# A change to a kernel

A Trainium2 kernel in raw Bass. Each change is traced through the code before it is run; then its result is given, and at the end why.

## The inputs

From the reference program:

~~~python
D_MODEL = 1024
BATCH = 1
SEQ = 512
DEPTH = 2
MEM_LEN = 256
N_BRANCH = 4
CHUNK = 64
EPS = 1e-6
MLSTM_HEADS = 4
MLSTM_HD = D_MODEL // (N_BRANCH * MLSTM_HEADS)
MLSTM_W = MLSTM_HEADS * MLSTM_HD
CONV_WIDTH = 4
GLA_HEADS = 4
GLA_DK = D_MODEL // (2 * N_BRANCH * GLA_HEADS)
GLA_DV = D_MODEL // (N_BRANCH * GLA_HEADS)
GLA_QK_W = GLA_HEADS * GLA_DK
GLA_V_W = GLA_HEADS * GLA_DV
GLA_RANK = 16
GLA_TAU = 16.0
S5_GROUP = 16
S5_GROUPS = D_MODEL // (N_BRANCH * S5_GROUP)
S5_W = S5_GROUPS * S5_GROUP
S5_STATE = 64
S5_DT_MIN = 0.001
S5_DT_MAX = 0.1
HGRN_HEADS = 4
HGRN_DK = D_MODEL // (N_BRANCH * HGRN_HEADS)
HGRN_W = HGRN_HEADS * HGRN_DK
XATTN_HEADS = 4
XATTN_HD = D_MODEL // XATTN_HEADS
MLP_HIDDEN = 4 * D_MODEL
MIX_SPLIT_WIDTHS = (
    MLSTM_W, MLSTM_W, MLSTM_W, MLSTM_HEADS, MLSTM_HEADS, MLSTM_W,
    GLA_QK_W, GLA_QK_W, GLA_V_W, GLA_RANK, GLA_V_W,
    S5_W,
    HGRN_W, HGRN_W, HGRN_W, HGRN_W,
    N_BRANCH * D_MODEL,
)
~~~

The reference program's inputs, by name, type and shape:

~~~text
x: float32 [1, 512, 1024]
mem: float32 [1, 256, 1024]
norm_mix: float32 [2, 1024]
w_in: float32 [2, 1024, 7192]
mlstm_conv_w: float32 [2, 4, 512]
mlstm_conv_b: float32 [2, 512]
mlstm_i_bias: float32 [2, 4]
mlstm_f_bias: float32 [2, 4]
mlstm_norm: float32 [2, 256]
gla_w_a2: float32 [2, 16, 128]
gla_b_a: float32 [2, 128]
gla_norm: float32 [2, 256]
s5_lam_re: float32 [2, 16, 64]
s5_lam_im: float32 [2, 16, 64]
s5_b_re: float32 [2, 16, 64, 16]
s5_b_im: float32 [2, 16, 64, 16]
s5_c_re: float32 [2, 16, 16, 64]
s5_c_im: float32 [2, 16, 16, 64]
s5_d: float32 [2, 16, 16]
s5_log_step: float32 [2, 16]
s5_w_glu: float32 [2, 256, 512]
s5_b_glu: float32 [2, 512]
hgrn_lb_logits: float32 [2, 256]
hgrn_norm: float32 [2, 256]
w_branch: float32 [2, 4, 256, 1024]
w_out: float32 [2, 1024, 1024]
norm_xattn: float32 [2, 1024]
norm_mem: float32 [2, 1024]
xattn_w_q: float32 [2, 1024, 1024]
xattn_w_kv: float32 [2, 1024, 2048]
xattn_w_o: float32 [2, 1024, 1024]
norm_mlp: float32 [2, 1024]
mlp_w1: float32 [2, 1024, 4096]
mlp_w2: float32 [2, 4096, 1024]
norm_final: float32 [1024]
~~~

## The kernel

This version passes the check below. Parts that the changes do not touch are left out, as marked.

~~~python
from contextlib import ExitStack
import numpy as np
import concourse.bass as bass
from concourse import mybir
F32 = mybir.dt.float32
F32R = mybir.dt.float32r
I32 = mybir.dt.int32
ALU = mybir.AluOpType
ACT = mybir.ActivationFunctionType
P = 128
D = 1024
KC = D // P
SEQ = 512
DEPTH = 2
MEM = 256
CH = 64
NCH = SEQ // CH
TT = SEQ // P
EPS = 1e-6
HD = 64
GDK = 32
RANK = 16
S5_T = 4
S5_N = SEQ // S5_T
S5_TILES = 8
HIDDEN = 4 * D
BW = 256
# ... lines 28 to 30 left out
PI = float(np.pi)
COL = {}
# ... lines 33 to 39 left out
PROW = {}
_at = 0
for _name, _n in (("norm_mix", 8), ("norm_xattn", 8), ("norm_mem", 8), ("norm_mlp", 8), ("mlstm_conv_w", 16),
                  ("mlstm_conv_b", 4), ("mlstm_norm", 2), ("gla_norm", 2), ("hgrn_norm", 2), ("s5_d", 2),
                  ("gla_b_a", 1), ("s5_b_glu", 4), ("lb0", 2), ("lb1", 2), ("s5_lam_re", 8), ("s5_lam_im", 8),
                  ("norm_final", 8), ("if_bias", 1), ("step", 8), ("hg_c0", 2), ("hg_c1", 2)):
    PROW[_name] = _at
    _at += _n
NROW = _at
# ... lines 49 to 55 stand in the diff
LEVELS = [0, 32, 16, 8, 4, 2, 1]
def shape_constants():
    c = np.zeros((P, NCONST), np.float32)
    def put(name, a):
        at, n = CCOL[name]
        c[:a.shape[0], at:at + n] = a
    r = np.arange(P)
    put("ident", np.eye(P, dtype=np.float32))
    put("head_mean", (r[:, None] // HD == r[None, :] // HD).astype(np.float32) / HD)
    put("mean", np.full((P, P), 1.0 / D, np.float32))
    put("ones", np.ones((P, 64), np.float32))
    t = np.arange(CH)
    put("neg", np.where(r[:, None] % CH <= t[None, :], 0.0, NEG).astype(np.float32))
    put("reset", np.broadcast_to((np.arange(SEQ) % CH != 0).astype(np.float32), (P, SEQ)))
    pair = np.zeros((4, 2, P), np.float32)
    head = np.zeros((4, 4, 64), np.float32)
# ... lines 72 to 74 left out
    both = np.zeros((P, 2, 256), np.float32)
# ... lines 76 to 78 left out
    put("pair_sel", both.reshape(P, 512))
    four = np.zeros((4, 32, 256), np.float32)
    four[:, 0:4] = head.reshape(4, 256)
    put("head_sel", four.reshape(P, 256))
    put("parity", np.stack([(r // 16) % 2 == 0, (r // 16) % 2 == 1], 1).astype(np.float32))
    pick = np.zeros((P, 36), np.float32)
    for g in range(4):
        for h in range(4):
# ... lines 87 to 92 stand in the diff
    for n, w in enumerate(LEVELS):
        if w == 0:
            m[:, n] = s == tt
        else:
            m[:, n] = (s // (2 * w) == tt // (2 * w)) & (s % (2 * w) < w) & (tt % (2 * w) >= w)
    return c, m.reshape(P, -1)
def block_order():
    order = [(n, "full") for n in ("r_i", "g_v", "r_f", "r_q", "g_qk", "g_r", "r_g", "gate3_0", "m_q", "m_k", "m_v", "m_o",
                                   "branch3_0", "gate3_1", "branch3_1", "gate3_2", "branch3_2", "gate3_3", "branch3_3", "s_u")]
    order += [(f"{what}1_{c}", "full") for c in range(4) for what in ("gate", "branch")]
# ... lines 103 to 116 left out
UNIT, UNITS = {}, []
# ... lines 118 to 127 left out
def is_last(u):
    name, part = UNITS[u]
    return part == units_of(name) - 1
ALL_UNITS = DEPTH * NUNIT
# ... lines 132 to 134 left out
PER_LAYER = dict(
# ... lines 136 to 140 left out
    hg_gate_in=4, hg_kq_ready=1, s5_sin_in=2, th_ready=38, values_ready=10, gl_kq_ready=2, gl_gate_in=3, narrow_in=32, narrow_vector=2, narrow_tensor=3,
    hg_exp=8, hg_kt_ready=2, mlstm_cin_ready=4, s5_sin_ready=1, head_squares=6, head_factors=12, y_hi=8, gl_exp=8,
    mlstm_mth_ready=4, mlstm_a1=2, gl_kt_ready=1, s5_u_ready=2, mlstm_stack_ready=5, mlstm_rows_split=4, mlstm_rows_out=5,
    mlstm_mex_ready=1, mlstm_mbd_ready=1, s5_xp_zero=2, s5_ct_ready=2, s5_bt_ready=4, s5_sq=2, s5_tanh=2,
# ... lines 145 to 151 stand in the diff
    attn_mx_ready=4, attn_p_ready=16, attn_osplit_ready=8, up_squared=32, up_ready=32, unscaled_hi=8,
    unscaled_ready=8)
def build(nc, ins, out):
    (x, mem, norm_mix, w_in, mlstm_conv_w, mlstm_conv_b, mlstm_i_bias, mlstm_f_bias, mlstm_norm, gla_w_a2, gla_b_a,
# ... lines 156 to 158 left out
    mem_scratch = nc.dram_tensor("mem_scratch", (P, KC * MEM), F32, kind="Internal").ap()
    ctx = ExitStack()
    with ctx:
        def sb(name, shape, dt=F32):
            return ctx.enter_context(nc.sbuf_tensor(name, shape, dt))
        X = sb("x_t", [P, KC, SEQ])
        Hhi = sb("h_hi", [P, KC, SEQ], F32R)
        Hlo = sb("h_lo", [P, KC, SEQ], F32R)
        merged_at = nc.sbuf_base
        MG = sb("merged", [P, KC, SEQ])
        MG_R = nc.alloc_sbuf_tensor_at("merged_split", [P, KC, SEQ], F32R, offset=merged_at)
# ... lines 170 to 174 left out
        YR = sb("work", [P, 8 + 33, 512])
# ... lines 176 to 178 left out
        KTlo = nc.alloc_sbuf_tensor_at("keys_lo", [P, KC, MEM], F32R, offset=phases_at)
        GROWS = nc.alloc_sbuf_tensor_at("gate_rows", [P, 2048], F32R, offset=phases_at)
        AROWS, BROWS = GROWS[:, 0:512], GROWS[:, 512:768]
        head_sel = GROWS[:, 768:1280].rearrange("p (h a m) -> p h a m", h=4, a=2)
        pair_sel = GROWS[:, 1280:1792].rearrange("p (n j m) -> p n j m", n=2, j=2)
        TH = sb("gate_t", [P, 2, SEQ])
        CO = sb("consts_sb", [P, NCONST])
        LM = sb("masks_sb", [P, len(LEVELS), CH], I32)
        PTA = sb("params_all", [P, DEPTH, NROW])
# ... lines 188 to 191 left out
        R = lambda a, n=1: YR[:, 8 + a:8 + a + n, :]
        flat = lambda ap: ap.rearrange("p a b -> p (a b)")
        LP = R(25)[0:36, 0, :]
        NW = R(31)[:, 0, 0:192].rearrange("p (k c) -> p k c", k=KC)
        NWS = R(31)[:, 0, 256:512].rearrange("p (k c) -> p k c", k=KC)
        NT = R(30)[:, 0, :]
        Rf = lambda a, n: flat(R(a, n))
        def const(name):
            at, n = CCOL[name]
            return CO[:, at:at + n]
        ident, head_mean, mean_w = const("ident"), const("head_mean"), const("mean")
        ones64, neg_mask, reset = const("ones"), const("neg"), const("reset")
        parity = const("parity")
        now = [0]
        col = lambda name, n=0, ahead=0: PTA[:, now[0] + ahead, PROW[name] + n:PROW[name] + n + 1]
        colr = lambda name, n, parts: PTA[parts, now[0], PROW[name] + n:PROW[name] + n + 1]
        def of_layer(s, count):
            return s, count + now[0] * PER_LAYER[s.name]
        def psum_set(name):
            n = now[0] * NBLOCK + BLOCK[name]
            return n % 2, n // 2
# ... lines 213 to 219 stand in the diff
            shape[axis] = n
            return a.to_broadcast(shape)
        def sem(name):
            return ctx.enter_context(nc.semaphore(name))
# ... lines 224 to 239 left out
        nw_in, narrow_v, narrow_pe = sem("narrow_in"), sem("narrow_vector"), sem("narrow_tensor")
        y_act, y_hi, y_ready = sem("y_act"), sem("y_hi"), sem("y_ready")
        mg_ready, mghi_ready, mgs_ready = sem("mg_ready"), sem("mghi_ready"), sem("mg_split_ready")
        x_ready = sem("x_ready")
        values_ready = sem("values_ready")
        VALUES_AT = {"hg": 4, "gl": 8, "mlstm": 10}
        class Mixer:
            def __init__(self, pre, tiles, dk, q, k, v, g, gr, e, xx, att, kt, state, o, sq, gscale, oscale, norm):
                self.pre, self.J, self.dk, self.gscale, self.oscale, self.norm = pre, tiles, dk, gscale, oscale, norm
                self.W = tiles * SEQ
                self.Q, self.K, self.Gc = Rf(q, tiles), Rf(k, tiles), Rf(g, tiles)
                self.V = Rf(v, 2).rearrange("p (t c) -> p t c", t=TT)
                self.GR = R(gr, 2)
                self.E = [Rf(e + tiles * i, tiles) for i in range(2)]
                self.X = [Rf(xx + tiles * i, tiles) for i in range(2)]
                self.att = Rf(att, 2)
                self.KT = Rf(kt, tiles).rearrange("p (t c) -> p t c", t=TT)
                self.per = P // dk
                self.S = Rf(state, 2)[:, :tiles * 7 * HD].rearrange("p (j c v) -> p j c v", j=tiles, c=7)
# ... lines 259 to 261 left out
                self.d_ready, self.e_ready, self.x_ready = sem(pre + "_diff"), sem(pre + "_exp"), sem(pre + "_x")
                self.lev_done, self.picked = sem(pre + "_scores"), sem(pre + "_picked")
                self.within, self.kd_ready = sem(pre + "_within_chunks"), sem(pre + "_kdecay_ready")
                self.kt_done, self.kt_ready = sem(pre + "_kt_done"), sem(pre + "_kt_ready")
                self.kv_done, self.s_ready = sem(pre + "_kv_done"), sem(pre + "_state_ready")
                self.o_done = sem(pre + "_o_done")
            def score_bank(self, level, h):
# ... lines 269 to 278 stand in the diff
        MONES = R(4)[:, 0, 64:128]
        WORK = YR[:, :, :].rearrange("p a b -> p (a b)")
        def ones_and_values(rows, t, h):
            one, v = 512 * (8 + 4) + 64, 512 * (8 + 5) + t * BW + HD * h
            return WORK[rows, one:2 * v - one].rearrange("p (a s) -> p a s", a=2)[:, :, 0:64]
        MQK = [R(a)[:, 0, :] for a in (9, 0, 1, 2)]
        MTHG = [R(16 + j)[:, 0, :] for j in range(4)]
        MBD = Rf(14, 4).rearrange("p (h t s) -> p h t s", h=4, t=TT)
        MATT = Rf(18, 2).rearrange("p (b c) -> p b c", b=2)
        MKT = Rf(20, 2).rearrange("p (t j b v) -> p t j b v", t=TT, j=2, b=2)
        MS = [Rf(a, 2)[:, 0:7 * 128].rearrange("p (c v) -> p c v", c=7) for a in (22, 28)]
# ... lines 290 to 292 left out
        MAW = Rf(32, 1)[:, 0:256].rearrange("p (t c) -> p t c", t=TT)
# ... lines 294 to 298 left out
        XP = Rf(0, 4).rearrange("p (r t u c) -> p r u t c", r=2, u=S5_T, t=8)
        CL = Rf(0, 4).rearrange("p (r j t c) -> p r j t c", r=2, j=S5_T, t=8)
        BT = Rf(8, 4).rearrange("p (t r s) -> p t r s", t=8, r=2)
        U4 = YR[:, 5:7, :].rearrange("p a b -> p (a b)").rearrange("p (t n) -> p t n", t=8)
        KST = Rf(16, 2).rearrange("p (j t c) -> p j t c", j=S5_T, t=8)
        SW = [Rf(20 + 2 * n, 2).rearrange("p (t n) -> p t n", t=8) for n in range(2)]
        TB = [PHASES[:, 1024 * n:1024 * n + 1024].rearrange("p (t n) -> p t n", t=8) for n in range(2)]
        SZ = [Rf(4, 2), Rf(6, 2)]
        ST = [Rf(12, 2), Rf(14, 2), Rf(18, 2)]
        SX = [Rf(28 + 2 * n, 2).rearrange("p (t n) -> p t n", t=8) for n in range(2)]
        UU = R(26, 2)
        T4 = [Rf(20, 2), Rf(28, 2)]
        GATE_AHEAD = {(2, 1): R(10, 2), (2, 2): R(12, 2), (0, 1): R(30, 2)}
        WGLU = Rf(8, 2).rearrange("p (k c) -> p k c", k=2)
# ... lines 313 to 317 left out
        s_names = ("prm", "sin_in", "sin_ready", "xp_zero", "xp_ready", "cp_ready", "ct_done", "ct_ready", "bt_done", "bt_ready", "kk_done", "kk_ready",
                   "cl_ready", "u_ready", "w_done", "u4_in", "x_ready", "y_done", "wglu_in", "ys_ready", "sq", "poly", "tanh",
# ... lines 320 to 323 left out
        MBASE = Rf(28, 4).rearrange("p (k m) -> p k m", k=KC)
        MMhi = YS_R[:, 28:32, :].rearrange("p a b -> p (a b)").rearrange("p (k m) -> p k m", k=KC)
        MMlo = YS_R[:, 32:36, :].rearrange("p a b -> p (a b)").rearrange("p (k m) -> p k m", k=KC)
        MMX = Rf(16, 4).rearrange("p (k m) -> p k m", k=KC)
        KThi = YS_R[:, 36:40, :].rearrange("p a b -> p (a b)").rearrange("p (k m) -> p k m", k=KC)
# ... lines 329 to 331 left out
        PB = [Rf(0, 2).rearrange("p (t m) -> p t m", t=TT), Rf(2, 2).rearrange("p (t m) -> p t m", t=TT)]
# ... lines 333 to 345 left out
        FB = [G[(DEPTH * NBLOCK - 2) % 2], G[(DEPTH * NBLOCK - 1) % 2], M[0:2], M[2:4]]
# ... lines 347 to 352 left out
        block = ctx.enter_context(nc.Block())
        def chained(eng, chain):
            count = {}
            def do(ins, s=None):
                s = chain if s is None else s
                count[s.name] = count.get(s.name, 0) + 1
                ins.then_inc(s, 1)
                eng.wait_ge(s, count[s.name])
# ... lines 361 to 371 left out
        def _(sp):
            sp.dma_start(CO[:, 0:P], consts[:, 0:P]).then_inc(p_x[0], 16)
            for t in range(TT):
                sp.dma_start(R(2 * t, 2).rearrange("p a b -> p (a b)"), x[0, t * P:(t + 1) * P, :]).then_inc(p_x[t], 16)
                if t == 0:
                    sp.wait_ge(p_vec, 1)
                    sp.dma_start(Rf(24, 1)[0:KC, 0:P], norm_mix[0].rearrange("(a b) -> a b", b=P)).then_inc(p_x[0], 16)
            def param_rows(l, landed):
                stage = Rf(24 + l, 1)[:, 0:P]
                for name, src in (("norm_mix", norm_mix), ("norm_xattn", norm_xattn), ("norm_mem", norm_mem),
# ... lines 382 to 384 left out
                    n = src.shape[1] // P
                    sp.dma_start(stage[PROW[name]:PROW[name] + n, :],
                                 src[l].rearrange("(a b) -> a b", b=P)).then_inc(landed, 16)
                    yield
                sp.dma_start(stage[PROW["mlstm_conv_w"]:PROW["mlstm_conv_w"] + 16, :],
                             mlstm_conv_w[l].rearrange("k (a b) -> (k a) b", b=P)).then_inc(landed, 16)
                yield
                sp.dma_start(stage[PROW["s5_d"]:PROW["s5_d"] + 2, :],
                             s5_d[l].rearrange("(a g) h -> a (g h)", a=2)).then_inc(landed, 16)
                yield
                for name, src in (("s5_lam_re", s5_lam_re), ("s5_lam_im", s5_lam_im)):
                    sp.dma_start(stage[PROW[name]:PROW[name] + 8, :],
                                 src[l].rearrange("(t a) q -> t (a q)", a=2)).then_inc(landed, 16)
                    yield
                for m in range(2):
                    sp.dma_start(stage[PROW[f"lb{m}"]:PROW[f"lb{m}"] + 2, :],
                                 hgrn_lb_logits[m].rearrange("(a b) -> a b", b=P)).then_inc(landed, 16)
                    yield
                sp.dma_start(stage[PROW["norm_final"]:PROW["norm_final"] + 8, :],
                             norm_final.rearrange("(a b) -> a b", b=P)).then_inc(landed, 16)
                yield
                r = PROW["if_bias"]
# ... lines 407 to 410 left out
                for a in range(2):
                    src = s5_log_step[l].rearrange("(t a) -> a t", a=2)[a:a + 1, :]
                    sp.dma_start(SM[64 * a:64 * a + 64, 16 + 8 * l:24 + 8 * l],
                                 src.to_broadcast([64, 8]), allow_slow_non_contiguous=True).then_inc(landed, 16)
                    yield
            for L in range(DEPTH):
                now[0] = L
                for unit, (name, part) in enumerate(UNITS):
                    u = L * NUNIT + unit
                    row = part * 2 * P
                    def rows(src, c, r0=0):
                        return src[r0 + row:r0 + row + 2 * P, c:c + BW]
                    if name.startswith("branch"):
                        b, c = int(name[6]), int(name[8])
                        src = w_branch[L][b, :, c * BW:(c + 1) * BW]
                    elif name == "g_qk":
                        src = rows(w_in[L], COL["g_q"])
                    elif name in COL:
                        src = rows(w_in[L], COL[name])
                    elif name.startswith("gate"):
                        src = rows(w_in[L], COL["gates"] + int(name[4]) * D + int(name[6]) * BW)
                    elif name.startswith("out"):
                        src = rows(w_out[L], int(name[3]) * BW)
                    elif name.startswith("kv"):
                        src = rows(xattn_w_kv[L], int(name[2]) * BW)
                    elif name.startswith("q"):
                        src = rows(xattn_w_q[L], int(name[1]) * BW)
                    elif name.startswith("o"):
                        src = rows(xattn_w_o[L], int(name[1]) * BW)
                    elif name.startswith("up"):
                        src = rows(mlp_w1[L], (4 * int(name[2]) + int(name[4])) * BW)
                    else:
                        src = rows(mlp_w2[L], int(name[6]) * BW, int(name[4]) * D)
                    if u >= RING:
# ... lines 445 to 452 stand in the diff
                    if u == 4:
                        sp.dma_start(CO[:, P:], consts[:, P:]).then_inc(p_dma, 16)
                    if u == 8:
                        sp.dma_start(R(20, 4).rearrange("p (t a) b -> p t (a b)", t=2),
                                     mem[0].rearrange("(t p) d -> p t d", p=P)).then_inc(p_rows, 16)
                        sp.dma_start(LM[:, :, :], level_masks.rearrange("p (l c) -> p l c", c=CH)).then_inc(p_rows, 16)
# ... lines 459 to 479 left out
                    if (name, part) in U4_AFTER:
                        i4 = U4_AFTER.index((name, part))
                        if i4 == 0:
# ... lines 483 to 485 left out
                        for uu in range(S5_T):
                            j = S5_T - 1 - uu
                            src = UU[32 * i4:32 * i4 + 32, :, :].rearrange("p f (j n) -> p f j n", j=S5_T)[:, :, j, :]
                            sp.dma_start(U4[32 * uu:32 * uu + 32, i4::4, :], src).then_inc(ss["u4_in"], 16)
# ... lines 490 to 492 left out
                    if (name, part) == ("branch2_3", 0):
                        sp.wait_ge(p_out, 16)
                        sp.wait_ge(*of_layer(at["base_free"], 1))
                        sp.dma_start(Rf(28, 4), mem_scratch).then_inc(at["mem_base_in"], 16)
# ... lines 497 to 510 left out
        def _(pe):
            def mm(o, w, a, start=True, stop=True):
                return pe.matmul(o, w, a, start=start, stop=stop, skip_group_check=True)
            def parts(name, hi, lo, kind="fm", n=SEQ, ready=None, ready_at=0):
# ... lines 515 to 518 left out
                for un in range(units):
# ... lines 520 to 523 left out
                    for reg in range(nt):
                        for k in range(kcs):
# ... lines 526 to 538 left out
                            else:
                                per = 2 if nt == 4 else 1
                                o = G[s][reg // per][:, (reg % per) * BW:(reg % per) * BW + BW]
                                tok = slice(reg * P, reg * P + P)
# ... lines 543 to 546 left out
                            for q, (a, b) in enumerate(ops):
                                i = mm(o, a, b, start=start and q == 0, stop=last and q == 2)
# ... lines 549 to 561 left out
            def norm(n):
                pe.wait_ge(*of_layer(sq_used, 7 * n + 7))
                mm(M[3][:, :], mean_w, NS).then_inc(ms_done, 1)
            def norm_tokens(n, bank):
                pe.wait_ge(*of_layer(sq_used, 7 * n + 7))
# ... lines 567 to 572 stand in the diff
                    if m.J == 2:
                        pe.wait_ge(*of_layer(m.g_ready, 5))
                    else:
                        pe.wait_ge(*of_layer(head_rs, 4))
                else:
                    pe.wait_ge(*of_layer(m.x_ready, l))
# ... lines 579 to 585 stand in the diff
                    rows = slice(m.dk * (h % m.per), m.dk * (h % m.per) + m.dk)
                    base = (h // m.per) * SEQ
                    for c in range(NCH):
                        at_ = m.score_cols(h) + (c // 2) * CH
                        tok = slice(base + c * CH, base + c * CH + CH)
                        late = qq[rows, tok]
                        if l:
                            late = late.rearrange("p (n a c) -> p n a c", a=2, c=LEVELS[l])[:, :, 1, :]
                        i = mm(m.score_bank(l, h)[64 * (c % 2):64 * (c % 2) + 64, at_:at_ + n], kk[rows, tok], late)
# ... lines 595 to 607 stand in the diff
                    for c in range(NCH):
                        p0 = 64 * (c % 2)
                        at_ = (h // m.per) * 256 + (c // 2) * HD
                        i = mm(M[2 + c % 2][r0:r0 + m.dk, at_:at_ + HD], m.KT[p0:p0 + 64, c // 2, m.dk * h:m.dk * h + m.dk],
                               m.V[p0:p0 + 64, c // 2, HD * h:HD * h + HD])
                i.then_inc(m.kv_done, 1)
            def outputs(m):
                pe.wait_ge(*of_layer(m.s_ready, 2))
                for j in range(2):
                    for t in range(TT):
                        for a in range(2):
# ... lines 619 to 625 stand in the diff
                    pe.wait_ge(*of_layer(m.within, j + 1))
                    for c in range(1, NCH):
                        for h in (2 * j, 2 * j + 1):
                            rows = slice(64 * (h % 2), 64 * (h % 2) + 64)
                            jt, r0 = h // m.per, m.dk * (h % m.per)
                            at_ = (c // 2) * CH
                            i = mm(M[2 * (c % 2) + j][rows, at_:at_ + CH], m.S[r0:r0 + m.dk, jt, c - 1, :],
                                   m.Q[r0:r0 + m.dk, jt * SEQ + c * CH:jt * SEQ + (c + 1) * CH], start=False, stop=True)
                    i.then_inc(m.o_done, 1)
            def head_norm(n, sq):
                for j in range(2):
                    pe.wait_ge(*of_layer(head_sq, 2 * n + j + 1))
                    mm(M[2 + j][:, :], head_mean, sq[:, j, :]).then_inc(head_ms, 1)
# ... lines 639 to 649 left out
            def x_columns(t, ks, bank):
                for k in ks:
                    i = pe.transpose(bank(k)[:, t * P:(t + 1) * P], Rf(2 * t + k // 4, 1)[:, (k % 4) * P:(k % 4 + 1) * P], ident)
                return i
            def params(l):
                pe.wait_ge(p_x[1] if l else p_rows, 16 * 22 if l else 16 * 23)
                pe.transpose(M[l][:, 0:P], Rf(24 + l, 1)[:, 0:P], ident).then_inc(p_pe, 1)
            def mem_columns():
                pe.wait_ge(p_vec, 9)
                for n in range(4):
                    for k in range(2):
                        for t in range(2):
                            kc = 2 * n + k
                            i = pe.transpose(M[n][:, k * 256 + t * P:k * 256 + (t + 1) * P],
                                             Rf(20 + 2 * t + kc // 4, 1)[:, (kc % 4) * P:(kc % 4 + 1) * P], ident)
# ... lines 665 to 668 left out
            pe.transpose(G[0][0][:, 0:P], Rf(24, 1)[:, 0:P], ident).then_inc(p_pe, 1)
# ... lines 670 to 677 left out
            for L in range(DEPTH):
# ... lines 679 to 704 left out
                pe.wait_ge(*of_layer(narrow_v, 1))
                for k in range(KC):
                    g = k % 4
                    i = mm(M[3][32 * g:32 * g + 32, :], NWS[:, k, :], X[:, k, :], start=k < 4, stop=k >= 4)
# ... lines 709 to 712 left out
                pe.wait_ge(*of_layer(narrow_v, 2))
                mm(M[3][0:36, :], const("if_sel"), NT).then_inc(narrow_pe, 1)
                pe.wait_ge(*of_layer(params_in, 16 * 8))
                mm(M[2][:, :], WA2[:, :], NT).then_inc(narrow_pe, 1)
# ... lines 717 to 782 left out
                for j in range(2):
                    mm(M[1 + j][:, :], pair_sel[:, 0, j, :], AROWS).then_inc(ms["ib_done"], 1)
                    if j:
                        pe.wait_ge(*of_layer(ms["rows_out"], 1))
                    mm(M[3 if j == 0 else 0][:, :], pair_sel[:, 1, j, :], AROWS).then_inc(ms["aw_done"], 1)
# ... lines 788 to 792 left out
                for hp in range(2):
                    for j in range(2):
                        i = mm(M[hp][:, j * 256:j * 256 + 256], head_sel[:, 2 * j + hp, :, :], BROWS)
                    i.then_inc(ms["mex_mqk_done"], 1)
                for h in range(4):
                    rows = slice(64 * (h % 2), 64 * (h % 2) + 64)
                    for c in range(NCH):
                        tok = slice(c * CH, c * CH + CH)
                        at_ = (h // 2) * 256 + (c // 2) * CH
                        i = mm(M[2 + h % 2][64 * (c % 2):64 * (c % 2) + 64, at_:at_ + CH], MQK[2 + h // 2][rows, tok], MQK[h // 2][rows, tok])
# ... lines 803 to 813 left out
                for h in range(4):
                    rows = slice(64 * (h % 2), 64 * (h % 2) + 64)
                    for c in range(NCH):
                        p0 = 64 * (c % 2)
                        bank = M[2 * (c % 2) + h // 2]
                        at_ = (c // 2) * 128
                        w = MKT[p0:p0 + 64, c // 2, h // 2, h % 2, :]
                        i = mm(bank[rows, at_:at_ + 128].rearrange("p (a s) -> p a s", a=2), w, ones_and_values(slice(p0, p0 + 64), c // 2, h))
# ... lines 822 to 826 left out
                halves = [(hp, slice(64 * hp, 64 * hp + 64)) for hp in range(2)]
                for part in (1, 0):
                    for j in range(2):
                        for t in range(TT):
                            for hp, rows in halves:
                                h = 2 * j + hp
                                w = MV[:, t, HD * h:HD * h + HD] if part == 0 else ones64
                                mm(M[2 * part + j][rows, t * P:(t + 1) * P], w, MBD[:, hp * 2 + j, t, :], start=t == 0, stop=False)
                    for j in range(2):
                        for c in range(1, NCH):
                            for hp, rows in halves:
                                i = mm(M[2 * part + j][rows, c * CH:(c + 1) * CH], MS[j][rows, c - 1, 64 - 64 * part:128 - 64 * part],
                                       MQT[rows, j, c * CH:(c + 1) * CH], start=False, stop=True)
# ... lines 840 to 861 left out
                for f in range(2):
                    for t in range(4 * f, 4 * f + 4):
                        for u in range(S5_T):
                            for r in range(2):
                                i = mm(kk[32 * u:32 * u + 32, t, :], XP[:, r, u, t, :], CT[:, r, 32 * t:32 * t + 32],
# ... lines 867 to 876 left out
                for t in range(8):
                    for r in range(2):
                        at_ = (2 * (t // 4) + r) * S5_N
                        for a in range(2):
                            half = slice(64 * a, 64 * a + 64)
                            i = mm(M[t % 4][half, at_:at_ + S5_N], BT[:, t, r, half], U4[:, t, :])
# ... lines 883 to 886 left out
                branch_gemm(0, 3)
                gate_gemm(2, 0)
                gate_gemm(2, 1)
                pe.wait_ge(*of_layer(ss["cl_ready"], 1))
# ... lines 891 to 902 stand in the diff
                pe.wait_ge(*of_layer(ss["wglu_in"], 16))
                pe.wait_ge(*of_layer(ss["ge_ready"], 2))
                for n in range(4):
                    for k in range(2):
                        i = mm(M[n][:, :], WGLU[:, k, n * P:(n + 1) * P], GE[:, k, :], start=k == 0, stop=k == 1)
# ... lines 908 to 918 left out
                def attn_scores(h):
# ... lines 920 to 922 left out
                    for t in range(TT):
                        for k in (2 * h, 2 * h + 1):
                            for n, (q, kt) in enumerate(((Qhi, KThi), (Qhi, KTlo), (Qlo, KThi))):
                                i = mm(score_pair(h)[t // 2][:, (t % 2) * 256:(t % 2) * 256 + 256], q[:, k, t * P:(t + 1) * P],
# ... lines 927 to 945 left out
                def attn_out(h, k):
# ... lines 947 to 953 left out
                    (phi, plo), cols = PTB[h % 2], slice(h * 256 + k * P, h * 256 + (k + 1) * P)
                    for n, (v, p) in enumerate(((VMhi, phi), (VMlo, phi), (VMhi, plo))):
                        for m in range(2):
                            i = mm(out_pair(h)[k][:, :], v[:, m, cols], p[:, m, :], start=n == 0 and m == 0, stop=n == 2 and m == 1)
# ... lines 958 to 1002 left out
            for k in range(6):
                pe.wait_ge(u_hi, DEPTH * KC + k + 1)
                turned(k, (2, 3))
            for t in (0, 1):
                n = DEPTH * NBLOCK - 2 + t
# ... lines 1008 to 1010 left out
            pe.wait_ge(u_hi, DEPTH * KC + 7)
            turned(6, range(TT))
            pe.wait_ge(u_hi, DEPTH * KC + 8)
# ... lines 1014 to 1018 left out
        def _(act):
# ... lines 1020 to 1036 left out
            def squares(n, gain):
                for k in range(KC):
                    feed_past((f"out{k // 2}", f"o{k // 2}", f"down3_{k // 2}")[n - 1])
                    act.wait_ge(*of_layer(x_ready, (0, 0, 8, 40)[n] + k + 1))
# ... lines 1041 to 1148 left out
            for L in range(DEPTH):
# ... lines 1150 to 1265 left out
                for a in range(2):
                    rows = slice(64 * a, 64 * a + 4)
# ... lines 1268 to 1294 left out
                for a in range(2):
                    rows = slice(64 * a, 64 * a + 64)
# ... lines 1297 to 1324 left out
                for i4 in range(4):
                    for r in range(2):
                        src = M[i4][:, :].rearrange("p (f r n) -> p f r n", f=2, r=2)[:, :, r, :]
# ... lines 1328 to 1422 left out
                squares(3, "norm_mix" if L < DEPTH - 1 else "norm_final")
# ... lines 1424 to 1437 left out
        def _(dve):
            do = chained(dve, v_chain)
            def tt(o, a, b, op, s=None):
                do(dve.tensor_tensor(o, a, b, op), s)
# ... lines 1442 to 1446 left out
            def stt(o, a, sc, b, op0, op1, s=None):
                do(dve.scalar_tensor_tensor(out=o, in0=a, scalar=sc, in1=b, op0=op0, op1=op1), s)
# ... lines 1449 to 1452 left out
            def unscaled_low(gain, k, ahead):
                dve.wait_ge(u_hi, KC * (now[0] + ahead) + k + 1)
                stt(Ulo[:, k, :], X[:, k, :], col(gain, k, ahead), Uhi[:, k, :].bitcast(F32), ALU.mult, ALU.subtract, u_ready)
            def norm_low(n, gain, k0, k1):
                for k in range(k0, k1):
                    dve.wait_ge(*of_layer(hi_ready, 8 * n + k + 1))
                    stt(Hlo[:, k, :], X[:, k, :], col(gain, k), Hhi[:, k, :].bitcast(F32), ALU.mult, ALU.subtract, h_ready)
            def norm_out(gain):
                dve.wait_ge(*of_layer(rstd_ready, 2))
                for k in range(KC + 1):
                    if k < KC:
                        stt(TH[:, k % 2, :], X[:, k, :], col(gain, k), R(32)[:, 0, :], ALU.mult, ALU.mult, hx_ready)
                    if k:
                        dve.wait_ge(*of_layer(hi_ready, k))
                        stt(Hlo[:, k - 1, :], TH[:, (k - 1) % 2, :], 1.0, Hhi[:, k - 1, :].bitcast(F32), ALU.mult, ALU.subtract, h_ready)
            th_n = [0]
            def gate_out(name, dst, s=None):
                st, used = psum_set(name)
                for b in range(2):
                    th_n[0] += 1
                    dve.wait_ge(*of_layer(th_ready, th_n[0]))
                    stt(dst[:, b, :], TH[:, b, :], 1.0, G[st][b][:, :], ALU.add, ALU.mult, th_used)
                    dve.nop().then_inc(gemm_free[st], 1)
            def merge(n, c):
                s, used = psum_set(f"branch{n}_{c}")
                for b in range(2):
# ... lines 1479 to 1482 left out
                    if n == 3:
                        stt(MG[:, k, :], TH[:, b, :], 1.0, G[s][b][:, :], ALU.add, ALU.mult, th_used)
                        dve.nop().then_inc(gemm_free[s], 1)
                    else:
                        t = GATE_AHEAD.get((n, c), TH)
                        stt(t[:, b, :], t[:, b, :], 1.0, G[s][b][:, :], ALU.add, ALU.mult)
# ... lines 1489 to 1492 left out
            def level_diff(m, l):
                w = LEVELS[l]
                if l >= 3:
                    dve.wait_ge(*of_layer(m.x_ready, l - 2))
                g = m.Gc.rearrange("p (n a c) -> p n a c", a=2, c=w)
                e = m.E[l % 2].rearrange("p (n a c) -> p n a c", a=2, c=w)
# ... lines 1499 to 1502 left out
            def level_mul(m, l):
                w = LEVELS[l]
                dve.wait_ge(*of_layer(m.e_ready, l))
                if l >= 3:
# ... lines 1507 to 1519 stand in the diff
                        do(dve.copy_predicated(r(m.att[:, b * w:(b + 1) * w]), bc(LM[:, l, :], 1, w // CH), r(bank[:, 0:w])), m.picked)
                        continue
                    dst = m.att[:, b * w:(b + 1) * w].rearrange("p (n s a c) -> p n s a c", n=w // CH, a=2, c=LEVELS[l])[:, :, :, 1, :]
                    src = r(bank[:, 0:w])[:, :, 0:CH // 2].rearrange("p n (s c) -> p n s c", c=LEVELS[l])
                    mask = LM[:, l, :].rearrange("p (s a c) -> p s a c", a=2, c=LEVELS[l])[:, :, 1, :]
                    do(dve.copy_predicated(dst, bc(mask, 1, w // CH), src), m.picked)
            def last_decay(m):
                g = m.Gc.rearrange("p (c t) -> p c t", t=CH)
                e0 = m.E[0].rearrange("p (c t) -> p c t", t=CH)
                tt(e0, ends(m).to_broadcast([P, m.W // CH, CH]), g, ALU.subtract, m.d_ready)
            def decayed(m):
                dve.wait_ge(*of_layer(m.e_ready, 7))
                tt(m.E[0], m.E[0], m.K, ALU.mult, m.kd_ready)
            def decayed_queries(m):
                dve.wait_ge(*of_layer(m.e_ready, 8))
                do(dve.tensor_tensor(m.Q, m.Q, m.E[1], ALU.mult), m.s_ready)
            def states(m):
                dve.wait_ge(*of_layer(m.kv_done, 1))
                eg = m.E[1].rearrange("p (c t) -> p c t", t=CH)
                for c in range(7):
                    for jt in range(m.J):
                        kv = M[2 + c % 2][:, jt * 256 + (c // 2) * HD:jt * 256 + (c // 2) * HD + HD]
                        last = m.s_ready if (c, jt) == (6, m.J - 1) else None
                        if c == 0:
                            do(dve.tensor_copy(m.S[:, jt, 0, :], kv), last)
                        else:
                            stt(m.S[:, jt, c, :], m.S[:, jt, c - 1, :], eg[:, jt * NCH + c, CH - 1:CH], kv, ALU.mult, ALU.add, last)
            def branch_out(n, o, rs, order, gain, gate):
                for j in range(2):
                    dve.wait_ge(*of_layer(head_rs, 4 * order + 2 * j + 2))
                    stt(o[:, j, :], o[:, j, :], col(gain, j), rs[:, j, :], ALU.mult, ALU.mult)
                    gate(j)
                y_low(n, o)
            def y_low(n, o):
                for j in range(2):
                    dve.wait_ge(*of_layer(y_hi, 2 * BRANCH_NO[n] + j + 1))
                    b = YB[BRANCH_AT[n]]
                    stt(b[1][:, j, :], o[:, j, :], 0.5, b[0][:, j, :].bitcast(F32), ALU.mult, ALU.subtract, y_ready)
            def conv(j):
                dve.wait_ge(*of_layer(ms["cin_ready"], j + 1))
                ts(MQK[j], CIN[:, j, 3:515], col("mlstm_conv_w", 12 + j), col("mlstm_conv_b", j), ALU.mult, ALU.add)
                for k in range(3):
                    stt(MQK[j], CIN[:, j, k:k + SEQ], col("mlstm_conv_w", 4 * k + j), MQK[j], ALU.mult, ALU.add,
# ... lines 1563 to 1571 left out
            do(dve.tensor_copy(PTA[:, 0, 0:KC], G[0][0][:, 0:KC]), p_vec)
            XB = (M[0], M[1], M[2], M[3], G[1][0], G[1][1], M[0], M[1])
            for k in range(KC):
                dve.wait_ge(u_hi, k + 1)
                stt(Ulo[:, k, :], XB[k][:, :] if k % 2 else X[:, k, :], col("norm_mix", k), Uhi[:, k, :].bitcast(F32), ALU.mult, ALU.subtract,
                    u_ready)
                if k % 2:
                    do(dve.tensor_copy(X[:, k, :], XB[k][:, :]), p_vec)
                if k == 6:
                    add_squares(0, 1, 2)
            add_squares(0, 2, 8)
            for L in range(DEPTH):
# ... lines 1584 to 1592 stand in the diff
                    do(dve.tensor_copy(PTA[:, 0, PROW["step"]:PROW["step"] + 8], SM[:, 16:24]))
                    dve.wait_ge(p_act, 5)
                    for t in range(2):
                        do(dve.tensor_scalar(flat(R(20 + 2 * t, 2)), flat(R(20 + 2 * t, 2)), SM[:, 44 + t:45 + t], None, ALU.mult),
                           p_vec if t else None)
                    l0, l1 = PTA[:, 0, PROW["lb0"]:PROW["lb0"] + 2], PTA[:, 0, PROW["lb1"]:PROW["lb1"] + 2]
# ... lines 1599 to 1601 left out
                    do(dve.memset(PTA[:, 0, PROW["hg_c0"]:PROW["hg_c0"] + 2], NEG))
                    do(dve.memset(PTA[:, 0, PROW["hg_c1"]:PROW["hg_c1"] + 2], 0.0))
                    dve.wait_ge(p_pe, 11)
                    do(dve.tensor_copy(PTA[:, 1, :], M[1][:, 0:NROW]))
                    do(dve.tensor_copy(PTA[:, 1, PROW["step"]:PROW["step"] + 8], SM[:, 24:32]), p_vec)
                E0, E1, X0, X1 = hg.E[0], hg.E[1], hg.X[0], hg.X[1]
                dve.wait_ge(*of_layer(hg.gate_in, 3))
                stt(X0, E0, 0.0, E1, ALU.min, ALU.subtract, hg.g_ready)
                tt(hg.K, X0, E0, ALU.subtract, hg.g_ready)
                for j in range(2):
                    js = slice(j * SEQ, (j + 1) * SEQ)
                    do(dve.tensor_tensor(SM[:, 50 + j:51 + j], col("hg_c1", j), col("hg_c0", j), ALU.subtract))
                    ts(X1[:, js], X0[:, js], SM[:, 50 + j:51 + j], None, ALU.add, s=hg.g_ready)
                for j in range(2):
                    js = slice(j * SEQ, (j + 1) * SEQ)
                    ts(X0[:, js], X0[:, js], col("hg_c1", j), col("hg_c0", j), ALU.add, ALU.max)
                dve.wait_ge(*of_layer(hg.gate_in, 4))
                tt(X0, X0, X1, ALU.add)
# ... lines 1620 to 1625 stand in the diff
                level_diff(hg, 2)
                dve.wait_ge(*of_layer(narrow_pe, 1))
                tt(NT, M[3][:, :], R(32)[:, 0, :], ALU.mult, narrow_v)
                do(dve.memset(hg.att, 0.0))
                if L == 0:
                    dve.wait_ge(p_act, 6)
                    for n, name in enumerate(("hg_c0", "hg_c1")):
                        stt(PTA[:, 1, PROW[name]:PROW[name] + 2], PS[:, 22 + n, 0:2], 0.0, PS[:, 20 + n, 0:2], ALU.min, ALU.subtract)
                pr = lambda n: PS[:, n, :]
                re_, im_ = PTA[:, now[0], PROW["s5_lam_re"]:PROW["s5_lam_re"] + 8], PTA[:, now[0], PROW["s5_lam_im"]:PROW["s5_lam_im"] + 8]
# ... lines 1636 to 1642 left out
                stt(pr(2), pr(5), -6.28125, pr(2), ALU.mult, ALU.add)
                stt(pr(2), pr(5), -(2 * PI - 6.28125), pr(2), ALU.mult, ALU.add)
# ... lines 1645 to 1650 left out
                stt(R(30)[:, 0, :], R(30)[:, 0, :], 0.0, R(31)[:, 0, :], ALU.min, ALU.subtract)
# ... lines 1652 to 1678 left out
                do(dve.memset(gl.att, 0.0))
# ... lines 1680 to 1697 left out
                def silu_of(j):
                    dve.wait_ge(*of_layer(ms["mth_ready"], j + 1))
                    stt(MQK[j], MTHG[j], 1.0, MQK[j], ALU.add, ALU.mult)
# ... lines 1701 to 1713 left out
                for a in range(2):
                    rows = slice(64 * a, 64 * a + 64)
                    do(dve.tensor_copy(head_sel[rows, :, a, :], const("head_sel")[rows].rearrange("p (h m) -> p h m", h=4)))
                do(dve.tensor_copy(GROWS[:, 1280:1792], const("pair_sel")))
# ... lines 1718 to 1720 left out
                stt(LP[32:36, :], LP[32:36, :], 0.0, R(21)[32:36, 0, :], ALU.min, ALU.subtract, ms["v1"])
# ... lines 1722 to 1752 left out
                tt(ck(it), ck(bmr), SM[0:4, 52:60].unsqueeze(2).to_broadcast([4, NCH, CH]), ALU.add)
                tt(ck(wx), ck(st), ck(bmr)[:, :, CH - 1:CH].to_broadcast([4, NCH, CH]), ALU.add, ms["v1"])
# ... lines 1755 to 1788 left out
                for a in range(2):
                    dve.wait_ge(*of_layer(ms["stack_ready"], 1 + a))
                    rows, low = slice(64 * a, 64 * a + 4), slice(64 * a + 32, 64 * a + 36)
# ... lines 1792 to 1852 left out
                def inputs(r, at_):
# ... lines 1854 to 1857 left out
                    for a in range(2):
                        rows = slice(64 * a, 64 * a + 64)
# ... lines 1860 to 2091 left out
~~~

## The check

Each version is built for the chip and then run in the instruction-level simulator with its race detector on. The run must end, and the outputs must be finite and agree with the reference within bounds. A version can fail by a data race, a semaphore race, a deadlock, NaN or inf, wrong values, a read of memory that it has not written, or a refusal by the build. The simulator fills memory that was never written with NaN and refuses most reads of bytes that still belong to an earlier tile.

## Change 1, to the kernel above

~~~diff
--- before.py
+++ after.py
@@ -49,7 +49,7 @@
 CCOL = {}
 _at = 0
 for _name, _n in (("ident", 128), ("head_mean", 128), ("mean", 128), ("ones", 64), ("neg", 64), ("reset", 512),
-                  ("pair_sel", 512), ("head_sel", 256), ("parity", 2), ("if_sel", 36)):
+                  ("pair_sel", 512), ("head_sel", 256), ("parity", 2), ("in_pair", 2), ("if_sel", 36)):
     CCOL[_name] = (_at, _n)
     _at += _n
 NCONST = _at
@@ -87,6 +87,7 @@
             pick[32 * g + h, h] = 1.0
             pick[32 * g + 4 + h, 32 + h] = 1.0
     put("if_sel", pick)
+    put("in_pair", np.stack([(r // GDK) % 2 == n for n in range(2)], 1).astype(np.float32))
     m = np.zeros((P, len(LEVELS), CH), np.int32)
     s = r[:, None] % CH
     tt = t[None, :]
@@ -145,7 +146,7 @@
     s5_val_ready=2, mghi_ready=8, attn_mm_hi=8, sq_ready=24, attn_kqv_hi=24, attn_kt_ready=8, attn_q_ready=8, attn_vm_ready=8,
     attn_p_exp=16, attn_pt_hi=8, attn_pt_ready=8, attn_ohi_ready=8, up_relu=32, up_hi=32, hx_ready=8, h_ready=24, hg_decay_ready=5,
     th_used=38, hg_diff=13, s5_prm=1, hg_picked=14, hg_x=6, hg_kdecay_ready=1, hg_state_ready=2, y_act=8, y_ready=8,
-    gl_diff=13, gl_picked=28, gl_x=6, mlstm_cv_ready=4, mlstm_v1=3, gl_kdecay_ready=1, gl_state_ready=2,
+    gl_diff=13, gl_picked=10, gl_x=6, mlstm_cv_ready=4, mlstm_v1=3, gl_kdecay_ready=1, gl_state_ready=2,
     mlstm_ib_ready=4, mlstm_mex_v=2, mlstm_matt_ready=2, mlstm_mkt_ready=2, mlstm_ms_ready=2, mlstm_mh_ready=2,
     s5_cp_ready=2, s5_xp_ready=2, s5_kk_ready=6, s5_cl_ready=1, s5_x_ready=1, s5_ys_ready=2, s5_poly=2, s5_ge_ready=2,
     attn_base_free=1, mg_ready=8, mg_split_ready=8, attn_mmx=8, attn_mm_ready=8, x_ready=48, sq_used=21,
@@ -213,7 +214,8 @@
         def first_unit(name):
             return now[0] * NUNIT + UNIT[name]
         G = [[ctx.enter_context(nc.psum_tensor(f"gemm{s}{b}", [P, 512], F32)) for b in range(2)] for s in range(2)]
-        M = [ctx.enter_context(nc.psum_tensor(f"mix{b}", [P, 512], F32)) for b in range(4)]
+        MIX = ctx.enter_context(nc.psum_tensor("mix", [P, 4 * 512], F32))
+        M = [MIX[:, 512 * b:512 * b + 512] for b in range(4)]
         def bc(ap, axis, n):
             a = ap.unsqueeze(axis)
             shape = list(a.shape)
@@ -269,10 +271,13 @@
                 return M[2 * (level % 2) + h % 2] if self.J == 2 else M[h]
             def score_cols(self, h):
                 return (h // 2) * 256 if self.J == 2 else 0
-            def slot(self, h):
-                return (h % 2) * 2 + h // 2 if self.J == 2 else h
+            def place(self, h, t):
+                return ((h % 2) * 2 + h // 2) * 256 + t * CH if self.J == 2 else ((h // 2) * 8 + t * 2 + h % 2) * CH
+        def pair_bank(level):
+            return 2 - 2 * (level % 2)
         hg = Mixer("hg", 2, HD, 4, 2, 6, 0, 8, 10, 14, 18, 20, 22, 10, 12, 1.0, 0.5, "hgrn_norm")
         gl = Mixer("gl", 1, GDK, 26, 27, 28, 32, 30, 10, 12, 14, 20, 22, 12, 10, 1.0 / 16.0, GDK ** -0.5, "gla_norm")
+        KEYS = [Rf(21, 1), Rf(23, 1)]
         CIN = YR[:, 8:8 + 5, :].rearrange("p a b -> p (a b)")[:, 0:4 * 515].rearrange("p (j t) -> p j t", j=4)
         MV = Rf(5, 2).rearrange("p (t c) -> p t c", t=TT)
         MO = [R(8)[:, 0, :], R(7)[:, 0, :]]
@@ -445,8 +450,8 @@
                         wait_for_place(sp, u)
                     sp.dma_start(WR[:, u % RING, :].rearrange("p (k c) -> p k c", k=2),
                                  src.rearrange("(k p) c -> p k c", p=P)).then_inc(raw_in[u % RING], 16)
-                    if u == 8 or (L < DEPTH - 1 and (name, part) == ("up1_0", 0)):
-                        nl = L if u == 8 else L + 1
+                    if u == 12 or (L < DEPTH - 1 and (name, part) == ("up1_0", 0)):
+                        nl = L if u == 12 else L + 1
                         for what, wide, to in (("m_i", 8, 0), ("g_a", RANK, 8)):
                             src = w_in[nl][:, COL[what]:COL[what] + wide].rearrange("(k p) c -> p k c", p=P)
                             sp.dma_start(NW[:, :, to:to + wide], src, allow_slow_non_contiguous=True).then_inc(nw_in, 16)
@@ -567,6 +572,15 @@
                 for t in range(TT):
                     i = mm(bank[:, t:t + 1], NS[:, t * P:(t + 1) * P], mean_w[:, 0:1])
                 return i
+            def pair_scores(m, l):
+                pe.wait_ge(*of_layer(m.picked, max(4, l + 2)))
+                for c in range(NCH):
+                    for p in range(2):
+                        rows = slice(64 * p, 64 * p + 64)
+                        o = M[pair_bank(l) + p][64 * (c % 2):64 * (c % 2) + 64, (c // 2) * P:(c // 2 + 1) * P]
+                        i = mm(o.rearrange("p (h x) -> p h x", h=2)[:, :, 0:CH // 2], KEYS[l % 2][rows, c * CH:(c + 1) * CH],
+                               m.X[l % 2][rows, c * CH:(c + 1) * CH])
+                i.then_inc(m.lev_done, 1)
             def scores(m, l):
                 if l == 0:
                     pe.wait_ge(*of_layer(m.kq_ready, 3 - m.J))
@@ -579,7 +593,8 @@
                 if m.J == 2 and l >= 2:
                     pe.wait_ge(*of_layer(m.picked, 2 * (l - 1)))
                 if m.J == 1 and l >= 1:
-                    pe.wait_ge(*of_layer(m.picked, 4 * l))
+                    pair_scores(m, l)
+                    return
                 kk, qq = (m.K, m.Q) if l == 0 else (m.X[l % 2], m.X[l % 2])
                 n = CH if l == 0 else CH // 2
                 for h in range(4):
@@ -595,13 +610,15 @@
                 i.then_inc(m.lev_done, 1)
             def decayed_keys(m):
                 pe.wait_ge(*of_layer(m.kd_ready, 1))
-                pe.wait_ge(*of_layer(m.picked, 2 * 7 if m.J == 2 else 4 * 7))
+                pe.wait_ge(*of_layer(m.picked, 2 * 7 if m.J == 2 else 9))
                 for j in range(m.J):
                     for t in range(TT):
                         i = pe.transpose(M[j][:, t * P:(t + 1) * P], m.E[0][:, j * SEQ + t * P:j * SEQ + (t + 1) * P], ident)
                     i.then_inc(m.kt_done, 1)
             def state_in(m):
                 pe.wait_ge(*of_layer(m.kt_ready, m.J))
+                if m.J == 1:
+                    pe.wait_ge(*of_layer(m.picked, 10))
                 pe.wait_ge(*of_layer(values_ready, VALUES_AT[m.pre]))
                 for h in range(4):
                     r0 = m.dk * (h % m.per)
@@ -619,7 +636,7 @@
                             part = slice(64 * a, 64 * a + 64)
                             for h in (2 * j, 2 * j + 1):
                                 rows = slice(64 * (h % 2), 64 * (h % 2) + 64)
-                                at_ = m.slot(h) * 256 + t * CH
+                                at_ = m.place(h, t)
                                 i = mm(M[2 * a + j][rows, t * CH:(t + 1) * CH], m.V[part, t, HD * h:HD * h + HD], m.att[part, at_:at_ + CH], start=t == 0, stop=False)
                     i.then_inc(m.within, 1)
                 for j in range(2):
@@ -891,12 +908,15 @@
                 pe.wait_ge(*of_layer(ss["x_ready"], 1))
                 for f in range(2):
                     for j in range(S5_T):
-                        for i4 in range(4):
-                            t = 4 * f + i4
-                            mm(M[f][32 * i4:32 * i4 + 32, j * S5_N:(j + 1) * S5_N], KST[:, j, t, :], U4[:, t, :], start=j == 0, stop=False)
-                            for r in range(2):
-                                i = mm(M[f][32 * i4:32 * i4 + 32, j * S5_N + 1:(j + 1) * S5_N], CL[:, r, j, t, :], SX[r][:, t, 0:S5_N - 1],
-                                       start=False, stop=r == 1)
+                        for what in range(3):
+                            for i4 in range(4):
+                                t, r = 4 * f + i4, what - 1
+                                rows = slice(32 * i4, 32 * i4 + 32)
+                                if what == 0:
+                                    mm(M[f][rows, j * S5_N:(j + 1) * S5_N], KST[:, j, t, :], U4[:, t, :], start=j == 0, stop=False)
+                                else:
+                                    i = mm(M[f][rows, j * S5_N + 1:(j + 1) * S5_N], CL[:, r, j, t, :], SX[r][:, t, 0:S5_N - 1],
+                                           start=False, stop=r == 1)
                     i.then_inc(ss["y_done"], 1)
                 block = gate_parts(2, 2)
                 some(block, 2)
@@ -1507,13 +1527,34 @@
                     dve.wait_ge(*of_layer(m.lev_done, l - 1))
                 v = lambda ap: ap.rearrange("p (n a c) -> p n a c", a=2, c=w)
                 e, xx, k, q = v(m.E[l % 2]), v(m.X[l % 2]), v(m.K), v(m.Q)
+                if m.J == 1:
+                    tt(v(KEYS[l % 2])[:, :, 0, :], e[:, :, 0, :], k[:, :, 0, :], ALU.mult)
+                    of_chunk = lambda ap: ap.rearrange("p (n s) c -> p n s c", s=CH // (2 * w))
+                    late = m.X[l % 2].rearrange("p (n h s c) -> p n h s c", h=2, s=CH // (2 * w), c=w)
+                    for h in range(2):
+                        stt(late[:, :, h, :, :], of_chunk(e[:, :, 1, :]), const("in_pair")[:, h:h + 1], of_chunk(q[:, :, 1, :]), ALU.mult,
+                            ALU.mult, m.x_ready if h else None)
+                    return
                 tt(xx[:, :, 0, :], e[:, :, 0, :], k[:, :, 0, :], ALU.mult)
                 tt(xx[:, :, 1, :], e[:, :, 1, :], q[:, :, 1, :], ALU.mult, m.x_ready)
             def pick(m, l):
                 dve.wait_ge(*of_layer(m.lev_done, l + 1))
-                nb = 2 if m.J == 2 else 4
-                w = 1024 // nb
-                for b in range(nb):
+                if m.J == 1:
+                    w = LEVELS[l]
+                    if l == 0:
+                        att = m.att.rearrange("p (j t h c) -> p j t h c", j=2, t=TT, h=2)
+                        for b in range(4):
+                            do(dve.copy_predicated(att[:, b // 2, :, b % 2, :], bc(LM[:, l, :], 1, TT),
+                                                   M[b][:, 0:256].rearrange("p (n c) -> p n c", c=CH)), m.picked)
+                        return
+                    b = pair_bank(l)
+                    dst = m.att.rearrange("p (n s a c) -> p n s a c", n=16, a=2, c=w)[:, :, :, 1, :]
+                    src = MIX[:, 512 * b:512 * b + 1024].rearrange("p (n c) -> p n c", n=16)[:, :, 0:CH // 2]
+                    mask = LM[:, l, :].rearrange("p (s a c) -> p s a c", a=2, c=w)[:, :, 1, :]
+                    do(dve.copy_predicated(dst, bc(mask, 1, 16), src.rearrange("p n (s c) -> p n s c", c=w)), m.picked)
+                    return
+                w = 512
+                for b in range(2):
                     bank = m.score_bank(l, b)
                     r = lambda ap: ap.rearrange("p (n c) -> p n c", c=CH)
                     if l == 0:
@@ -1584,9 +1625,6 @@
                 now[0] = L
                 th_n[0] = 0
                 norm_out("norm_mix")
-                dve.wait_ge(*of_layer(nw_in, 32))
-                do(dve.memset(NWS, 0.0))
-                tt(NWS[:, :, 0:24], NW, bc(PTA[:, L, PROW["norm_mix"]:PROW["norm_mix"] + KC], 2, 24), ALU.mult, narrow_v)
                 if L == 0:
                     dve.wait_ge(p_pe, 10)
                     do(dve.tensor_copy(PTA[:, 0, KC:], M[0][:, KC:NROW]))
@@ -1620,6 +1658,9 @@
                 for j in range(2):
                     js = slice(j * SEQ, (j + 1) * SEQ)
                     do(dve.tensor_tensor_scan(hg.Gc[:, js], reset, X0[:, js], 0.0, ALU.mult, ALU.add))
+                dve.wait_ge(*of_layer(nw_in, 32))
+                do(dve.memset(NWS, 0.0))
+                tt(NWS[:, :, 0:24], NW, bc(PTA[:, L, PROW["norm_mix"]:PROW["norm_mix"] + KC], 2, 24), ALU.mult, narrow_v)
                 gate_out("r_q", hg.Q.rearrange("p (j t) -> p j t", j=2))
                 do(dve.nop(), hg.g_ready)
                 level_diff(hg, 1)
~~~

### Trace

1. The diff, hunk by hunk.
 - CCOL gains `in_pair` (2 columns), and `put("in_pair")` fills it.
 - `gl_picked` goes from 28 to 10.
 - M becomes four 512-column views of one PSUM tensor, `MIX`.
 - `slot` becomes `place`. `pair_bank` and `KEYS` (`R` rows 21 and 23) are new.
 - The narrow-weight DMA moves from unit 8 to unit 12.
 - `pair_scores` replaces gl levels 1 to 6. The waits in `decayed_keys` and `state_in` change, and `outputs` uses `place`.
 - The S5 output matmuls are reordered.
 - `level_mul` and `pick` get a J == 1 form.
 - The NWS block moves behind the hg scans.

2. Constants. `(r // GDK) % 2 == n` stacks to [128, 2], the declared width. `if_sel` shifts by two through CCOL. The `p_dma` load `CO[:, P:]` covers the new columns, and DVE already uses `reset` from that load in the hg scans, before gl. SBUF grows by 8 bytes per partition.

3. PSUM. G takes four banks and MIX takes 4 * 512 * 4 = 8192 bytes, again four banks. Every printed matmul output stays inside one 512-column view. The new DVE read covers 1024 columns, two banks. The Trainium skill (Advanced Engine Details) says one instruction may read several PSUM banks. List uses such as `M[0:2]` still work.

4. Does the gl `picked` count match? Level 0 posts 4, and levels 1 to 6 post one each: 10. After level l the count is 4+l. hg still posts 2 * 7 = 14. `gl_x=6`: only h=1 posts `x_ready`, once per level for six levels. `gl_diff` is untouched.

5. Are bank reuses ordered? Odd levels use banks 0,1 and even levels 2,3. `max(4, l + 2)` gives 4, 4, 5, 6, 7, 8. Levels 1 and 2 need the level 0 picks: 4. Level 3 needs level 1's pick: 5. Level 6 needs level 4's: 8. `decayed_keys` writes M[0] and needs level 5: 9. `state_in` writes M[2] and M[3] and needs level 6: 10. While DVE picks level l, PE can write only the other pair. All these waits match.

6. Do different row tiles meet in one bank? The PSUM page warns that writes from different row tiles into one bank and quadrant collide. Here p=0 (rows 0-63) writes M[b] and p=1 writes M[b+1], so each row tile has its own bank. Every matmul is start and stop, so cleared bits harm no sum.

7. Data of `pair_scores`. For w=16, `late` views X as n=8, h=2, s=2, c=16, so chunk c owns columns 64c to 64c+63, head half h at 32h. Mask column h keeps rows with (r//32)%2 == h, so the sum over 64 rows contributes only head 2p+h. Output column is (c//2)*128 + h*64 + 0..31 in bank b+p. In the pick's 16 groups this is group 8p + 2t + h. `place` gives ((h//2)*8 + 2t + h%2)*64 for head h, the same group. For head 3, t=3 it is 15*64 = 960, and the last column is 1023 of 1024. Level 0 puts bank b at j=b//2, h=b%2: the same layout. For J == 2, `place` equals the former slot*256 + t*64.

8. The keys are only half written: `v(KEYS[l % 2])[:, :, 0, :]`, while PE loads all 64 columns per chunk. Is that a read of unwritten memory? Rows 20-23 were filled by the mem DMA (`R(20, 4)`) at unit 8, so they have been written. A stationary column affects only its own output partition, and a late key position fails the mask test `s % (2 * w) < w`, so its stale product is never copied. Level 1 (w=32) and level 6 (w=1) behave alike.

9. KEYS overlaps. gl.KT is row 20 alone. gl.S is the first 448 columns of row 22. Neither touches 21 or 23. hg.KT fills 20,21 and hg.S reaches row 23. Could gl overwrite them during hg outputs? gl level 1 first writes E[1] = row 11, which is the second tile of hg.o, itself formed after `o_done`. That buffer already forces gl levels behind the hg outputs. For l >= 3, `lev_done` l-1 covers level l-2's scores, so the KEYS rewrite is ordered just like X.

10. Later use of row 21: `stt(LP[32:36, :], LP[32:36, :], 0.0, R(21)[32:36, 0, :], ...)`. Its ScalarE writer stands in left-out lines, so its order against the gl keys cannot be read. The printed reader is in the later mLSTM part. MKT and MS reuse 20-23 after the last pick, which waits for `lev_done` 7.

11. Operands. The two `stt` calls have a [P,1] SBUF scalar and SBUF inputs on all partitions, all starting in quadrant 0. Their views have three free dims at most; for w=1, s=32 gives [8, 32, 1]. The predicated copy has dst, mask and src shaped [16, s, w]; its former form also had three free dims. Each VectorE call is chained with a wait.

12. Narrow weights. The DMA still posts 32 on `nw_in`. NWS posts `narrow_v` 1, and NT posts 2 afterwards, so order is kept. Deadlock? DVE now reaches NWS only after `p_pe` 11, `p_act` 5 and `gate_in` 4, whereas PE waits on `narrow_v` 1. PE's position of that wait relative to the params transposes and the r_f product is in left-out lines. The unit 12 load coincides with r_q, behind r_f, and NWS precedes `gate_out("r_q")`; `narrow_pe` 1 is wanted only after `level_diff(hg, 2)`. Nothing printed closes a cycle.

13. S5. For j=0, `what` 0 starts quadrants 32*i4 separately, then r=0 and r=1 add. For j=3, KST has start False and writes fresh columns whose bits j=0 cleared. The last `i` is what=2, i4=3, and PE matmuls complete in program order, so `y_done` covers all.

14. Weighing. Counts, layouts and bank waits all agree. The riskiest new access is PE's full read of KEYS; the earlier fill of rows 20-23, the mask in `pick` and `lev_done` close it. The residual risks are the hidden row 21 writer and the hidden PE position of the narrow wait. The forecast is a pass.

Verdict before the run: it passes the check (chance of passing: 77 in 100).

### Result

The version read memory that it had not written, or went out of bounds.

~~~text
RuntimeError: Attempt to read data for sbuf tensor work (id: 14) accessed memory that's potentially conflicting with
  - work_split_51 (line 177, 
~~~

## Trying a fix

The message refuses a read through `work` of bytes conflicting with `work_split_51`. Line 177 belongs to that tensor, not to the read, and stands left out; the message is cut after it. `KEYS[1]` is `Rf(23, 1)`, work row 31. The view `MMhi`, `YS_R[:, 28:32, :]`, covers that row, so layer 0 likely leaves it written as `work_split`. In layer 1 `hg.S` rewrites only 2 * 7 * 64 = 896 of its 1024 columns, so row 23 is rewritten only up to column 383. Level 1's new `v(KEYS[l % 2])[:, :, 0, :]` writes 32 early columns per chunk, but `pair_scores` reads 64: columns 416-447 and 480-511 remain old. Step 8 looked only at the `mem` load. A repair must write every key column. Writing the whole row also covers `KEYS[0]`; narrowing PE's read to the early columns would break the score layout at the levels with w below 32.

~~~diff
--- before.py
+++ after.py
@@ -1529,5 +1529,5 @@
                 e, xx, k, q = v(m.E[l % 2]), v(m.X[l % 2]), v(m.K), v(m.Q)
                 if m.J == 1:
-                    tt(v(KEYS[l % 2])[:, :, 0, :], e[:, :, 0, :], k[:, :, 0, :], ALU.mult)
+                    tt(KEYS[l % 2], m.E[l % 2], m.K, ALU.mult)
                     of_chunk = lambda ap: ap.rearrange("p (n s) c -> p n s c", s=CH // (2 * w))
                     late = m.X[l % 2].rearrange("p (n h s c) -> p n h s c", h=2, s=CH // (2 * w), c=w)
~~~

Each level now writes all 512 key columns through `work` before `x_ready`, so PE reads no old bytes. `E` and `K` are already read in both halves, and late key products fall outside the mask. No count or space changes, and `lev_done` still guards the rewrite from level 3 on. The remaining risks are a race on row 21 with its left-out ScalarE writer, or a fault in the narrow-weight order that this refusal hid. A pass is more likely than not. Chance of passing: 80 in 100.

The patched version passed the check.

The run confirms that the refused read is gone and that no further fault shows in this check; the patched version was not run on a chip. The patch cures the fault, adds no wait, and gives up the half-width key write. "A repair must write every key column" is too strong: only the uncovered columns of row 23 at level 1 need it, so a full write there alone is another place. That layer 0 leaves the row written through `work_split`, and that `YS_R` is the tensor that the message calls `work_split_51`, rest on left-out lines.

## Why change 1 failed

The rule comes from the message: most reads of `work`, a matmul's read of its operands among them, are refused where the bytes still count as written through another tensor over the same memory. Before the change the gl scores took their keys from `m.X[l % 2]`, whose early and late halves `level_mul` both wrote, so no read reached an unwritten column.

A chip would not be harmed. A stationary column reaches only its own output partition, and `(s % (2 * w) < w)` keeps late key positions from being copied. For the same reason the patch changes no score that `pick` keeps: it removes the refused read, not a wrong result.

The trace in hindsight. Step 8 asked the right question and closed it wrongly. It said "Rows 20-23 were filled by the mem DMA (`R(20, 4)`) at unit 8, so they have been written." That DMA is under `u == 8` with `u = L * NUNIT + unit`, so it runs only in layer 0, and the step did not follow the second layer. The names laid over the row were not checked either. Step 9 noted that "hg.S reaches row 23" without counting its 384 columns there, which would have left the tail that only gl's own writes could cover. Step 8's masking argument is sound for the values, but it does not answer a check made at the read. Step 14 repeated the error by letting the earlier fill, the mask and `lev_done` close this access. The other counts recomputed from the printed lines, `picked` 10, the bank waits and the `place` layout, hold, and the patched version passed with all of them unchanged.

To carry over. When a scratch view moves onto rows shared under two tensor names and is written only in part but read whole, find the last writer of every column, and its name, in the second layer as well as the first. Masking the result later does not excuse the read in this check.
